# A change to a kernel

A Trainium2 kernel in Tile for eight cores. Each change is traced through the code before it is run; then its result is given, and at the end why.

## The inputs

From the reference program:

~~~python
D_MODEL = 1024
BATCH = 1
SEQ = 1024
DEPTH = 1
GRID_W = 64
CTX_LEN = 256
D_MIX = D_MODEL
D_SSM = D_MIX // 2
SSM_HEADDIM = 64
SSM_HEADS = D_SSM // SSM_HEADDIM
SSM_STATE = 128
SSM_GROUPS = 2
SSM_CONV = 5
SSD_CHUNK = 128
XBC_DIM = D_SSM + 2 * SSM_GROUPS * SSM_STATE
D_CONV = D_MIX - D_SSM
CONV_WIDTH = 31
IN_COLS = D_SSM + XBC_DIM + 2 * SSM_HEADS + 2 * D_CONV
PEER_HEADS = 8
PEER_KEY_DIM = 256
N_KEYS = 128
N_EXPERTS = N_KEYS * N_KEYS
PEER_TOPK = 16
PEER_BLOCK = 128
EPS = 1e-6
kernel_name = "hymba_ssd_conformer_peer_dit_layer"
_first_inputs = setup_float32
~~~

The reference program's inputs, by name, type and shape, before any split over the cores:

~~~text
x: bfloat16 [1, 1024, 1024]
c: bfloat16 [1, 1024]
ctx: bfloat16 [1, 256, 1024]
c_ctx: bfloat16 [1024]
ada_w: bfloat16 [1, 1024, 6144]
ada_b: bfloat16 [1, 6144]
norm1_w: bfloat16 [1, 1024]
norm2_w: bfloat16 [1, 1024]
w_in: bfloat16 [1, 1024, 2576]
ssm_conv_w: bfloat16 [1, 5, 1024]
ssm_conv_b: bfloat16 [1, 1024]
ssm_dt_bias: bfloat16 [1, 2, 8]
ssm_a_log: bfloat16 [1, 2, 8]
ssm_d: bfloat16 [1, 8]
ssm_norm_w: bfloat16 [1, 512]
cfm_conv_w: bfloat16 [1, 31, 512]
cfm_conv_b: bfloat16 [1, 512]
cfm_ln_w: bfloat16 [1, 512]
cfm_ln_b: bfloat16 [1, 512]
w_out: bfloat16 [1, 1024, 1024]
peer_wq: bfloat16 [1, 1024, 2048]
peer_subkeys: bfloat16 [1, 8, 2, 128, 128]
peer_u: bfloat16 [1, 16384, 1024]
peer_v: bfloat16 [1, 16384, 1024]
final_norm_w: bfloat16 [1024]
~~~

## The kernel

This version passes the check below. Parts that the changes do not touch are left out, as marked.

~~~python
import numpy as np
import ml_dtypes
import concourse.bass as bass
import concourse.tile as tile
from concourse import mybir
BF = mybir.dt.bfloat16
F32 = mybir.dt.float32
I32 = mybir.dt.int32
AF = mybir.ActivationFunctionType
OP = mybir.AluOpType
AX = mybir.AxisListType
RG = [list(range(8))]
CAND = [16 // (a + 1) for a in range(8)]
NC = 50
def input_shard_spec():
    ax = ("core_a", "core_b", "hbm")
    return {
        "ada_w": (None, None, ax),
        "ada_b": (None, ax),
        "peer_u": (None, ax, None),
        "peer_v": (None, ax, None),
    }
# ... lines 23 to 47 left out
def kernel(tc, ins, outs):
    nc = tc.nc
    V, S, G, PE, SP = nc.vector, nc.scalar, nc.gpsimd, nc.tensor, nc.sync
    UNQ = nc.scalar
# ... lines 52 to 59 left out
    with es:
        C = es.enter_context(tc.sbuf_pool(name="const", bufs=1))
        PS = es.enter_context(tc.psum_pool(name="ps", bufs=1))
        P = es.enter_context(tc.sbuf_pool(name="persist", bufs=1))
        def bank(shape, dtype=F32, name="bank", tag="b"):
            return PS.tile(shape, dtype, name=name, tag=tag, bufs=4 if tag == "b" else 2)
        def mm(o, l, r, start, stop):
            PE.matmul(o, l, r, start=start, stop=stop)
        segs, cur = {}, [None, 0]
        def seg(name):
            ins_ = nc.cur_bb.bb.instructions
            if cur[0] is not None:
                segs.setdefault(cur[0], []).extend(ins_[cur[1]:])
            cur[0], cur[1] = name, len(ins_)
        def order(eng, *names, ready=False):
            et = eng.engine
            skip = () if ready else tc._collective_ready_signals
            ls = [[i for i in segs[n] if i.engine == et and i.name not in skip] for n in names]
            ls = [x for x in ls if x]
            for a, b in zip(ls, ls[1:]):
                for i in b:
                    for k in a:
                        tc.add_manual_dep(i, k.name, mybir.DependencyInfo(mybir.DependencyClass.NoSync, mybir.DependencyReason.DATA),
                                          reason="order")
        uid = [0]
        def rsqrt(s0, s1, r, eps):
            uid[0] += 1
            u = uid[0]
            v, y, t = (W.tile([128, 1], F32, name=f"r{c}{u}", tag=f"r{c}1") for c in "vyt")
            V.tensor_scalar(v[r], s0, s1, eps, OP.add, OP.add)
            V.tensor_scalar(y[r].bitcast(I32), v[r].bitcast(I32), -0.5, float(0x5F3759DF), OP.mult, OP.add)
            for _ in range(2):
                V.tensor_tensor(t[r], y[r], y[r], OP.mult)
                V.scalar_tensor_tensor(t[r], t[r], -0.5, v[r], OP.mult, OP.mult)
                V.scalar_tensor_tensor(y[r], t[r], 1.5, y[r], OP.add, OP.mult)
            return y
        cb = C.tile([128, 4, 128], BF, name="cb")
        ci = C.tile([128, 180], I32, name="ci")
        cc = C.tile([128, 16], F32, name="cc")
        ident, iota_b, mskF, mskB = cb[:, 0, :], cb[:, 1, :], cb[:, 2, :], cb[:, 3, :]
        xt = P.tile([128, 1024], BF, name="xt")
        skT = P.tile([128, 16, 128], BF, name="skT")
        xo = P.tile([128, 1024], F32, name="xo")
        g2b = P.tile([128, 1024], BF, name="g2b")
        fwb = P.tile([128, 1024], BF, name="fwb")
        h2T = P.tile([128, 8, 128], BF, name="h2T")
        uvb = P.tile([128, 16384], BF, name="uvb")
        big = P.tile([128, 24576], BF, name="big")
        t16 = P.tile([128, 8192], BF, name="t16")
        late = big
# ... lines 110 to 119 left out
        M = mx.enter_context(tc.sbuf_pool(name="mixer", bufs=1))
        W = mx.enter_context(tc.sbuf_pool(name="work", bufs=2))
        xw = M.tile([128, 2, 512], BF, name="xw")
        xd = M.tile([128, 2, 512], BF, name="xd")
        ST = M.tile([128, 2, 8, 128], BF, name="ST")
        sc0 = M.tile([128, 128], BF, name="sc0")
        sN = M.tile([128, 128], BF, name="sN")
        sA = M.tile([128, 128], BF, name="sA")
        sB = M.tile([128, 128], BF, name="sB")
        sC = M.tile([17, 256], BF, name="sC")
        sH = M.tile([31, 256], BF, name="sH")
        sD = M.tile([16, 128], BF, name="sD")
        V.memset(sD[:], 0.0)
        xh = W.tile([4, 1024], BF, name="xh", tag="xn", bufs=2)
        rowb = xo[:].bitcast(BF)[0:1, 0:1728]
        srow = M.tile([1, 40], BF, name="srow")
        w_out = M.tile([128, 8, 1024], BF, name="w_out")
# ... lines 137 to 153 left out
        G.dma_start(srow[:, 0:16], ins["ssm_dt_bias"][0].rearrange("a b -> (a b)").unsqueeze(0))
        G.dma_start(srow[:, 16:32], ins["ssm_a_log"][0].rearrange("a b -> (a b)").unsqueeze(0))
        G.dma_start(srow[:, 32:40], ins["ssm_d"][:])
        G.dma_start(rowb[:, 0:1024], ins["ssm_conv_b"][:])
# ... lines 158 to 166 left out
        smT = C.tile([128, 50], F32, name="smT")
        ctT = C.tile([128, 22], F32, name="ctT")
        pt = bank([128, 1024], BF)
        PE.transpose(pt[:, 0:22], sc0[0:22, :], cb[0:22, 0, 0:22])
        V.tensor_copy(ctT[:], pt[:, 0:22])
        th = W.tile([128, 16], F32, name="th_c")
        sc2 = C.tile([128, 2, 8], BF, name="sc2")
# ... lines 174 to 181 left out
        modm = C.tile([128, 6, 2], F32, name="modm")
        moda = C.tile([128, 8, 12], F32, name="moda")
        V.scalar_tensor_tensor(modm[:], pa[:, 0:12].rearrange("p (i c) -> p i c", c=2), 0.5,
                               ctT[:, 16:22].unsqueeze(2).to_broadcast([128, 6, 2]), OP.mult, OP.add)
        hp.__exit__(None, None, None)
        V.tensor_copy(w_x[0:1, 2:6:2, 0], modm[0:1, 0])
        SP.dma_start(w_x[:, 2:4], wv[:, 2:4, 512:1552])
        SP.dma_start(w_x[:, 4:8], wv[:, 4:8, 512:1552])
        def prs(o, ss, eps, V=V):
            p, n = o.shape
            v = W.tile([128, 2], F32, name="pv_", bufs=3)
            V.tensor_scalar(v[0:p, 0:n], ss, eps, None, OP.add)
            quake(o, v[0:p, 0:n], V)
        def quake(o, v, V=V):
            p, n = o.shape
            t = W.tile([128, 2], F32, name="pt_", bufs=3)[0:p, 0:n]
# ... lines 198 to 207 left out
        ssx = C.tile([128, 8], F32, name="ssx")
        rsx = C.tile([128, 8], F32, name="rsx")
        xn = W.tile([128, 1024], BF, name="xn", tag="xn", bufs=2)
        junk = W.tile([128, 1024], BF, name="junk", bufs=1)
# ... lines 212 to 215 left out
        for k in range(8):
            PE.transpose(pxs[k // 4][:, k % 4, :], xn[:, k * 128:(k + 1) * 128], ident)
        junk = W.tile([128, 1024], BF, name="junk", bufs=1)
        S.activation(junk[0:4], xh[:], AF.Square, accum_out=ssx[0:4, 1:2])
        prs(rsx[0:4, 1:2], ssx[0:4, 1:2], 1024e-6)
        xnh = W.tile([4, 1024], BF, name="xnh", tag="xn", bufs=2)
        V.tensor_scalar(xnh[:], xh[:], rsx[0:4, 1:2], 32.0, OP.mult, OP.mult)
        ph = bank([128, 8, 4], BF, name="ph")
        for k in range(8):
            PE.transpose(ph[:, k, :], xnh[:, k * 128:(k + 1) * 128], cb[0:4, 0, 0:4])
        for q in range(2):
            junk = W.tile([128, 1024], BF, name="junk", bufs=1)
# ... lines 228 to 233 left out
        mod = moda[:].rearrange("p r (i c) -> p (r i) c", c=2)
        pt = bank([128, 1024], BF)
        PE.transpose(pt[:, 0:8], sN[0:8, :], cb[0:8, 0, 0:8])
        n1T = C.tile([128, 8], F32, name="n1T")
        V.tensor_copy(n1T[:], pt[:, 0:8])
        cvT = C.tile([128, 112], F32, name="cvT")
        pt = bank([128, 1024], BF, tag="v")
        PE.transpose(pt[:, 0:40], sB[0:40, :], cb[0:40, 0, 0:40])
        V.tensor_scalar(cvT[:, 0:40], pt[:, 0:40], 0.5, None, OP.mult)
        for j in range(8):
            for k in range(5):
                w1 = cvT[:, k * 8 + j:k * 8 + j + 1]
                if k % 3 == 1:
                    S.activation(dgx[:, j, k], ident, AF.Copy, scale=w1)
                else:
                    V.tensor_scalar(dgx[:, j, k], ident, w1, None, OP.mult)
        pt = bank([128, 1024], BF, tag="u")
        for j in range(2):
            PE.transpose(pt[:, j * 32:j * 32 + 31], sH[:, j * 128:(j + 1) * 128], cb[0:31, 0, 0:31])
        V.tensor_scalar(cvT[:, 40:102].rearrange("p (j k) -> p j k", j=2), pt[:, 0:64].rearrange("p (j k) -> p j k", j=2)[:, :, 0:31], 0.5, None, OP.mult)
        pt = bank([128, 1024], BF, tag="u")
        PE.transpose(pt[:, 0:10], sD[0:10, :], cb[0:10, 0, 0:10])
        V.tensor_scalar(cvT[:, 102:112], pt[:, 0:10], 0.5, None, OP.mult)
        dgc = M.tile([128, 2, 5, 128], BF, name="dgc")
        vvT = C.tile([128, 34], F32, name="vvT")
        pt = bank([128, 1024], BF, tag="u")
        for j in range(2):
            PE.transpose(pt[:, j * 32:j * 32 + 17], sC[:, j * 128:(j + 1) * 128], cb[0:17, 0, 0:17])
        V.tensor_scalar(vvT[:].rearrange("p (j k) -> p j k", j=2), pt[:, 0:64].rearrange("p (j k) -> p j k", j=2)[:, :, 0:17], 0.5, None, OP.mult)
        hlf2 = C.tile([1, 128], BF, name="hlf2")
        one1 = C.tile([35, 128], BF, name="one1")
        hlf1 = C.tile([1, 128], BF, name="hlf1")
        V.memset(hlf1[:], 0.5)
        V.memset(one1[:], 1.0)
        cf = C.tile([128, 5, 128], F32, name="cf")
        triF, triB, sGT, sLT, ones32 = (cf[:, q, :] for q in range(5))
        neg = C.tile([128, 2, 128], BF, name="neg")
# ... lines 271 to 277 left out
        zp = M.tile([128, 2, 18, 64], BF, name="uva")
        V.memset(zp[:, :, 0], 0.0)
        V.memset(zp[:, :, 17], 0.0)
        uph = M.tile([128, 2, 2, 94], BF, name="uph")
        V.memset(uph[:], 0.0)
        xcT = M.tile([128, 2, 260], BF, name="xcT")
        V.memset(xcT[:, :, 0:2], 0.0)
        V.memset(xcT[:, :, 258:260], 0.0)
        pr = bank([128, 512], name="prow")
        mm(pr[:, 0:40], one1[0:1], srow[:], True, True)
        abc = C.tile([128, 16], F32, name="abc")
        dbc = C.tile([128, 8], F32, name="dbc")
# ... lines 290 to 292 left out
        ws1 = C.tile([128, 2, 8], F32, name="ws1")
# ... lines 294 to 303 left out
        uns = [W.tile([128, 1024], BF, name="un", bufs=3) for _ in range(3)]
# ... lines 305 to 316 left out
        SP.dma_start(ci[:], d_i[:])
        def diags(dst, src, lo, hi, n):
            for o in range(lo, hi, n):
                m = min(n, hi - o)
                G.tensor_tensor(dst[:, o:o + m], ident.unsqueeze(1).to_broadcast([128, m, 128]),
                                src[:, o:o + m].unsqueeze(2).to_broadcast([128, m, 128]), OP.mult)
        dgc2 = dgc[:].rearrange("p a b c -> p (a b) c")
        G.tensor_copy(dgc2[0:1, 0:10, 0], moda[0:1, 0, 0:10])
# ... lines 325 to 329 left out
        hT = M.tile([128, 8, 132], BF, name="hT")
        seg('hT')
        for k in range(8):
            if k < 4:
                V.tensor_scalar(hT[:, k, 2:130], pxs[0][:, k], ws1[:, 0, k:k + 1], mod[:, k, 0:1], OP.mult, OP.add)
            else:
                S.activation(hT[:, k, 2:130], pxs[1][:, k - 4], AF.Identity, bias=mod[:, k, 0:1], scale=ws1[:, 0, k:k + 1])
        hh = W.tile([128, 8, 4], F32, name="hh", bufs=1)
        V.tensor_tensor(hh[:], ph[:], ws1[:, 0].unsqueeze(2).to_broadcast([128, 8, 4]), OP.mult)
        V.tensor_tensor(hh[:], hh[:], mod[:, 0:8, 0:1].to_broadcast([128, 8, 4]), OP.add)
        V.tensor_scalar(hT[:, :, 0:2], hh[:, :, 0:2], cc[:, 0:1], None, OP.mult)
        V.tensor_scalar(hT[:, :, 130:132], hh[:, :, 2:4], cc[:, 1:2], None, OP.mult)
# ... lines 342 to 346 left out
        for q in range(2):
# ... lines 348 to 350 left out
            xc = W.tile([128, 1024], BF, name="xc", tag="xn", bufs=2)
# ... lines 352 to 354 left out
            for k in range(8):
                PE.transpose(pc[:, k, :], xc[:, k * 128:(k + 1) * 128], ident)
            seg(None)
            pcx.append(pc)
# ... lines 359 to 362 left out
        g1b = M.tile([128, 1024], BF, name="g1b")
        modf = C.tile([128, 16], BF, name="modf")
        V.tensor_copy(modf[:, 0:8], mod[:, 16:24, 0])
        V.tensor_copy(modf[:, 8:16], mod[:, 40:48, 0])
        seg("g1b")
        for w, dst in ((0, g1b),):
            for q in range(2):
                p = bank([128, 512], name="pgb2", tag="u")
                for k in range(4):
                    mm(p[:, k * 128:(k + 1) * 128], modf[:, w + q * 4 + k:w + q * 4 + k + 1].to_broadcast([128, 128]), ident, True, True)
                S.copy(dst[:, q * 512:(q + 1) * 512], p[:])
        seg(None)
        hp.__exit__(None, None, None)
        hp = tc.high_priority(offset=6000)
        hp.__enter__()
        def softplus(o, ps, n):
            ab_ = W.tile([128, 32], F32, name="spa")
            u = W.tile([128, 32], F32, name="spu")
            y = W.tile([128, 32], F32, name="spy")
            e = W.tile([128, 32], F32, name="spe")
            f = W.tile([128, 32], F32, name="spf")
# ... lines 384 to 396 left out
        pd = bank([128, 512], name="pdt", tag="v")
        mm(pd[:, 0:16], one1[0:1], srow[:, 0:16], True, False)
        for k in range(8):
            mm(pd[:, 0:16], hT[:, k, 2:130], w_x[:, k, 1024:1040], False, k == 7)
        xbT = M.tile([128, 8, 132], BF, name="xbT")
        for j0 in (0, 3, 6):
# ... lines 403 to 405 left out
            for kh, j in [(kh, j) for kh in range(2) for j in range(n)]:
                for k in range(kh * 4, kh * 4 + 4):
                    c0 = (j0 + j) * 128
                    mm(pb[:, j * 132:(j + 1) * 132], w_x[:, k, c0:c0 + 128], hT[:, k, :],
                       k == 0 and j == 0, k == 7 and j == n - 1)
            seg(None)
            o = xbT[:, j0:j0 + n, :].rearrange("p a b -> p (a b)")
            (S.copy if j0 == 3 else V.tensor_copy)(o, pb[:, 0:n * 132])
            if j0 == 0:
                dt = C.tile([128, 16], F32, name="dt")
                ac = C.tile([128, 16], F32, name="ac")
                softplus(dt[:], pd[:, 0:16], 16)
                V.tensor_tensor(ac[:], dt[:], abc[:], OP.mult)
                pk = bank([128, 512], name="pcum", tag="v")
                mm(pk[:, 0:8], triF, ac[:, 0:8], True, True)
                mm(pk[:, 8:16], triB, ac[:, 8:16], True, True)
                mm(pk[:, 16:32], ones32, ac[:], True, True)
                acum = C.tile([128, 32], F32, name="acum")
                nac = C.tile([128, 16], F32, name="nac")
                V.tensor_copy(acum[:], pk[:, 0:32])
                V.tensor_scalar(nac[:], acum[:, 0:16], -1.0, None, OP.mult)
                stm = M.tile([128, 8, 132], BF, name="stm")
                ets = C.tile([128, 16], F32, name="ets")
                eac = C.tile([128, 16], F32, name="eac")
                wst = C.tile([128, 16], F32, name="wst")
                t3 = W.tile([128, 16], F32, name="t3", bufs=1)
# ... lines 432 to 436 left out
        def silu2(o, ps, n, tag="th512"):
            t = W.tile([128, 384 if tag == "thc" else 512], F32, name="ths", tag=tag, bufs=1 if tag == "thc" else 2)
            S.activation(t[:, 0:n], ps, AF.Tanh)
            V.scalar_tensor_tensor(o, t[:, 0:n], 1.0, ps, OP.add, OP.mult)
        def conv_t(src, j0, nj, t0, o):
            p = bank([128, 512], name="pcv")
            mm(p[:, 0:nj * 128], hlf1[:], rowb[:, j0 * 128:(j0 + nj) * 128], True, False)
            for j in range(nj):
                for k in range(5):
                    mm(p[:, j * 128:(j + 1) * 128], src[:, j0 + j, t0 + k:t0 + k + 128], dgx[:, j0 + j, k], False, j == nj - 1 and k == 4)
            silu2(o, p[:, 0:nj * 128], nj * 128)
        xs = M.tile([128, 512], BF, name="xs")
        Bn = M.tile([128, 256], BF, name="Bn")
        BCT = M.tile([128, 4, 128], BF, name="BCT")
        conv_t(xbT, 4, 2, 0, Bn[:])
        conv_t(xbT, 0, 4, 0, xs[:])
        def hb(ap):
            return ap.unsqueeze(2).to_broadcast([128, 8, 64])
        v3 = lambda ap: ap.rearrange("p (h c) -> p h c", c=64)
        V.tensor_copy(stm[:, :, 128:132].bitcast(F32), ets[:].rearrange("p (d h) -> p h d", d=2))
        for d in range(2):
            V.tensor_tensor(v3(xw[:, d]), v3(xs[:]), hb(wst[:, d * 8:d * 8 + 8]), OP.mult)
            p = bank([128, 512], name="pst")
            for g in range(2):
                mm(p[:, g * 256:(g + 1) * 256], Bn[:, g * 128:(g + 1) * 128], xw[:, d, g * 256:(g + 1) * 256], True, True)
            (V.tensor_copy if d == 1 else S.copy)(stm[:, :, d * 64:(d + 1) * 64], p[:].rearrange("p (h c) -> p h c", c=64))
        hp.__exit__(None, None, None)
        wo = ins["w_out"][0].rearrange("(k p) c -> p k c", p=128)
# ... lines 465 to 469 left out
        sk = M.tile([128, 16, 128], BF, name="sk")
        rcv = M.tile([128, 8, 132], BF, name="rcv")
# ... lines 472 to 475 left out
        pcr = bank([128, 512], name="pcr", tag="v")
        mm(pcr[0:8, 0:128], ac[:, 0:8], triF, True, True)
        mm(pcr[0:8, 128:256], ac[:, 8:16], triB, True, True)
        cr = fwb[:].bitcast(F32)[0:8, 0:256]
        cqs = [sC[0:8], sH[0:8], fwb[0:8, 512:768]]
        S.copy(cr, pcr[0:8, 0:256])
        for i in range(3):
            cq = cqs[i]
# ... lines 484 to 489 left out
        pt = bank([128, 1024], BF, tag="u")
        PE.transpose(pt[:, 0:20], sA[0:20, :], cb[0:20, 0, 0:20])
        V.tensor_copy(smT[:, 0:8], pt[:, 0:8])
        lnh = C.tile([128, 12], F32, name="lnh")
        V.tensor_scalar(lnh[:], pt[:, 8:20], 0.5, None, OP.mult)
        catT = M.tile([128, 8, 128], BF, name="catT")
        hp = tc.high_priority(offset=3000)
        hp.__enter__()
        for q in range(2):
            for k in range(8):
                o = hcT[:, k, q * 128:(q + 1) * 128]
                if q == 0:
                    V.tensor_scalar(o, pcx[q][:, k], ws1[:, 1, k:k + 1], mod[:, k, 1:2], OP.mult, OP.add)
                else:
                    S.activation(o, pcx[q][:, k], AF.Identity, bias=mod[:, k, 1:2], scale=ws1[:, 1, k:k + 1])
        pd = bank([128, 512], name="pdc", tag="v")
        for q in range(2):
            o = pd[:, q * 16:(q + 1) * 16]
            mm(o, one1[0:1], srow[:, 0:16], True, False)
            for k in range(8):
                mm(o, hcT[:, k, q * 128:(q + 1) * 128], w_x[:, k, 1024:1040], False, k == 7)
        dtc = C.tile([128, 2, 16], F32, name="dtc")
        acc = C.tile([128, 2, 16], F32, name="acc")
        softplus(dtc[:].rearrange("p a b -> p (a b)"), pd[:, 0:32], 32)
        V.tensor_tensor(acc[:], dtc[:], abc[:].unsqueeze(1).to_broadcast([128, 2, 16]), OP.mult)
        pk = bank([128, 512], name="pcumc", tag="v")
        mm(pk[:, 0:8], sGT, acc[:, 0, 0:8], True, False)
        mm(pk[:, 0:8], ones32, acc[:, 1, 0:8], False, True)
        mm(pk[:, 8:16], sLT, acc[:, 0, 8:16], True, True)
        mm(pk[:, 16:24], sGT, acc[:, 1, 0:8], True, True)
        mm(pk[:, 24:32], sLT, acc[:, 1, 8:16], True, False)
        mm(pk[:, 24:32], ones32, acc[:, 0, 8:16], False, True)
        wsc = C.tile([128, 4, 8], F32, name="wsc")
        wc = C.tile([128, 4], F32, name="wc")
        seg('wsc')
        S.activation(wsc[:].rearrange("p a b -> p (a b)"), pk[:, 0:32], AF.Exp)
        V.tensor_tensor(wsc[:], wsc[:], dtc[:].rearrange("p a (d h) -> p (a d) h", d=2), OP.mult)
        V.tensor_tensor(wsc[:], wsc[:], cc[:, 2:10].unsqueeze(1).to_broadcast([128, 4, 8]), OP.mult)
        V.tensor_reduce(wc[:], wsc[:], AX.X, OP.add)
        seg(None)
# ... lines 530 to 534 left out
        for j, m in ((0, 128), (1, 64)):
            for k in range(8):
                mm(pxc[0:m, j], w_c[:, k, j * 128:j * 128 + m], hcT[:, k], k == 0, k == 7)
            (V.tensor_copy if j == 0 else S.copy)(xcT[0:m, j, 2:258], pxc[0:m, j])
        p = bank([128, 512], name="pcvc")
        for q in range(2):
            o = q * 192
            mm(p[:, o:o + 192], hlf1[:], rowb[:, 1536:1728], True, False)
            for k in range(5):
                mm(p[:, o:o + 128], xcT[:, 0, q * 128 + k:q * 128 + k + 128], dgc[:, 0, k], False, False)
            for k in range(5):
                mm(p[:, o + 128:o + 192], xcT[0:64, 1, q * 128 + k:q * 128 + k + 128], dgc[0:64, 1, k, 0:64], False, k == 4)
        xbc = M.tile([128, 2, 192], BF, name="xbc")
# ... lines 548 to 550 left out
        xwc = M.tile([128, 2, 2, 64], BF, name="xwc")
# ... lines 552 to 554 left out
        snd = M.tile([128, 8, 2, 64], BF, name="snd")
# ... lines 556 to 570 left out
        thg = W.tile([128, 512], F32, name="thg", tag="thg", bufs=1)
        um = M.tile([128, 2, 128], BF, name="um")
# ... lines 573 to 601 left out
        sin = M.tile([128, 8, 2, 64], BF, name="sin")
# ... lines 603 to 610 left out
        for n in range(16):
            V.tensor_scalar(dgv[:, n], ident, vvT[:, n:n + 1], None, OP.mult)
        seg(None)
        UT = [k3(u) for u in UTs]
        id2 = M.tile([128, 128], BF, name="id2")
        def put(e, un, eng, ident=ident):
            p = bank([128, 8, 128], BF, name="put", tag="u")
            for k in range(8):
                PE.transpose(p[:, k], un[:, k * 128:(k + 1) * 128], ident)
            (S.copy if eng == 0 else V.tensor_copy)(UT[e], p[:])
        def un_load(q, un, e):
            q.dma_start(un, ins["peer_u"][0, e * 128:(e + 1) * 128, :])
        seg("xd")
        for d in range(2):
            V.tensor_tensor(v3(xd[:, d]), v3(xs[:]), hb(dt[:, d * 8:d * 8 + 8]), OP.mult)
        y0 = fwb[:].bitcast(F32)
        V.tensor_tensor(v3(y0), v3(xs[:]), hb(dbc[:]), OP.mult)
        seg(None)
        for k in range(8):
            seg("fold0" if k < 1 else "fold")
            for q in range(2):
                G.tensor_tensor(w_out[:, k, q * 512:(q + 1) * 512], w_out[:, k, q * 512:(q + 1) * 512], g1b[:, q * 512:(q + 1) * 512], OP.mult)
# ... lines 633 to 636 left out
        for d in range(2):
            for q in range(2):
                p = bank([128, 4, 128], name="prb")
                mm(p[:], one1[32:35], rw[:, q * 4:q * 4 + 4, d * 128:(d + 1) * 128], True, False)
                mm(p[:], ident, neg[:, d].unsqueeze(1).to_broadcast([128, 4, 128]), False, True)
                for h in range(4):
                    c = d * 8 + q * 4 + h
# ... lines 644 to 650 left out
        thz = W.tile([128, 512], F32, name="thz", tag="th512")
        zs = M.tile([128, 512], BF, name="zs")
# ... lines 653 to 657 left out
        for j in range(4):
            o = p[:, j * 128:(j + 1) * 128]
            mm(o, rowb[:, (4 + j) * 128:(5 + j) * 128], hlf2[:], True, False)
            for k in range(5):
                mm(o, dgx[:, 4 + j, k], xbT[:, 4 + j, k:k + 128], False, k == 4)
# ... lines 663 to 666 left out
        for g in range(2):
            mm(pbc[:, g * 128:(g + 1) * 128], BCT[:, g], BCT[:, 2 + g], True, True)
        BC = M.tile([128, 2, 128], BF, name="BC")
        S.copy(BC[:].rearrange("p g l -> p (g l)"), pbc[:, 0:256])
        for d in range(2):
            for q in range(2):
                V.tensor_tensor(ST[:, d, q * 4:q * 4 + 4], ST[:, d, q * 4:q * 4 + 4], BC[:, q].unsqueeze(1).to_broadcast([128, 4, 128]), OP.mult)
        seg(None)
        seg('pyd')
        ez = M.tile([128, 2, 512], BF, name="ez")
# ... lines 677 to 699 left out
        with tc.high_priority(offset=4000):
            seg('poff')
            for d in range(2):
# ... lines 703 to 705 left out
                yt = W.tile([128, 512], F32, name="yt", tag="th512")
# ... lines 707 to 711 left out
            ssg = C.tile([128, 2], F32, name="ssg")
            rg = C.tile([128, 2], F32, name="rg")
            for g in range(2):
                junk = W.tile([128, 1024], BF, name="junk", bufs=1)
# ... lines 716 to 723 left out
            for j in range(4):
                PE.transpose(pgt[:, j], gn[:, j * 128:(j + 1) * 128], ident)
            V.tensor_tensor(catT[:, 0:4], pgt[:], lnh[:, 8:12].unsqueeze(2).to_broadcast([128, 4, 128]), OP.mult)
            seg(None)
        pcf = bank([128, 512], name="pcf", tag="v")
# ... lines 729 to 734 left out
        seg('pcf')
        mm(pcf[:], one1[0:1], rowb[:, 1024:1536], True, False)
        cvh = M.tile([128, 256], BF, name="cvh")
        V.tensor_copy(cvh[:], pch[:].rearrange("p a b c -> p (a b c)"))
        for j in range(2):
            mm(pcf[:, j * 128:(j + 1) * 128], cvh[:, j * 128:(j + 1) * 128], ident, False, False)
        for j in range(2):
            for k in range(17):
                mm(pcf[:, 256 + j * 128:384 + j * 128], zp[:, j, k:k + 2, :], dgv[:, j * 17 + k], False, j == 1 and k == 16)
        seg(None)
        seg('ln')
        st = W.tile([128, 6], F32, name="bnst")
        mv = W.tile([128, 2], F32, name="mv")
        rl = W.tile([128, 1], F32, name="rl")
# ... lines 749 to 758 left out
        for j in range(4):
            PE.transpose(plt[:, j], ln[:, j * 128:(j + 1) * 128], ident)
        seg(None)
        seg('lt')
        lt = W.tile([128, 4, 128], F32, name="lt", tag="th512")
        ltt = W.tile([128, 4, 128], F32, name="ltt", tag="th512")
# ... lines 765 to 770 left out
        ws2 = C.tile([128, 8], F32, name="ws2")
# ... lines 772 to 778 left out
        with tc.high_priority(offset=-1000):
            for i, e in enumerate((3, 4, 5, 11, 12, 13, 14, 15)):
                seg("put1" if i < 2 else "pt%d" % e)
                put(e, lu[i], 0 if i < 2 else i % 2)
            seg(None)
        seg("ring")
        ring = [W.tile([128, 1024], BF, name="un", bufs=3) for _ in range(3)]
# ... lines 786 to 789 left out
        for q in range(2):
            seg("pops%d" % q)
            p = bank([128, 512], name="pop")
            sl = slice(q * 512, (q + 1) * 512)
            mm(p[:], ident, xt[:, sl], True, False)
            for k in (0, 1, 2, 3):
                mm(p[:], catT[:, k], w_out[:, k, sl], False, False)
            pops.append(p)
        seg(None)
        with tc.high_priority(offset=4000):
            ss2 = C.tile([128, 4], F32, name="ss2")
            seg('popc')
            for q in range(2):
                p = pops[q]
                sl = slice(q * 512, (q + 1) * 512)
                for k in (4, 5, 6, 7):
                    mm(p[:], catT[:, k], w_out[:, k, sl], False, k == 7)
                junk = W.tile([128, 1024], BF, name="junk", bufs=1)
                S.activation(junk[:, 0:512], p[:], AF.Square, accum_out=ss2[:, q:q + 1])
# ... lines 809 to 812 left out
            xn2 = W.tile([128, 1024], BF, name="xn2", tag="xn", bufs=2)
# ... lines 814 to 816 left out
            for k in range(8):
                PE.transpose(ph2[k // 4][:, k % 4, :], xn2[:, k * 128:(k + 1) * 128], ident)
            for k in range(8):
                if k < 4:
                    V.tensor_scalar(h2T[:, k], ph2[0][:, k], ws2[:, k:k + 1], mod[:, 24 + k, 0:1], OP.mult, OP.add)
                else:
                    S.activation(h2T[:, k], ph2[1][:, k - 4], AF.Identity, bias=mod[:, 24 + k, 0:1], scale=ws2[:, k:k + 1])
            for q in range(2):
# ... lines 825 to 833 left out
        V.tensor_copy(id2[0:1, 0:8], h2T[0:1, :, 0])
        V.tensor_copy(id2[:], ident)
        with tc.high_priority(offset=0):
            for q in range(2):
                seg("psk%d" % q)
                p = bank([128, 8, 128], BF, name="psk", tag="u")
                for k in range(8):
                    PE.transpose(p[:, k], sk[:, q * 8 + k], id2[:])
                S.copy(skT[:, q * 8:(q + 1) * 8], p[:])
                seg(None)
        with tc.high_priority(offset=0):
# ... lines 845 to 848 left out
        for e in (9, 10):
            un = W.tile([128, 1024], BF, name="un", bufs=3)
# ... lines 851 to 855 left out
        R = es.enter_context(tc.sbuf_pool(name="peer", bufs=1, reuse_waits="tile"))
        W = es.enter_context(tc.sbuf_pool(name="work2", bufs=2, reuse_waits="tile"))
        qT = R.tile([128, 16, 128], BF, name="qT", tag="qi")
        for m in range(4):
# ... lines 860 to 865 left out
            seg(None)
            (V.tensor_copy if m % 2 == 0 else S.copy)(qT[:, m * 4:m * 4 + 4], p[:])
        order(V, "hT", "xc")
        order(PE, "pxb0", "pc", "pxb3")
        order(V, "dgv", "rec")
        order(V, "xd", "um", "rec", "pz", "pbct", "pbc", "pyd", "poff", "bn", "gn", "n2")
        order(PE, "ctx2", "phc")
        order(PE, "ctx2", "prb", "pz", "pbct", "pch0", "pbc", "pch1", "pyd", "poff", "pcf", "put0", "pgt", "pops0", "plt", "pops1", "popc", "put1", "n2")
        order(S, "ctx2", "um", "prb")
        order(S, "wsc", "prb")
        order(S, "gn", "put0", "lt", "popc", "put1", "n2")
        order(SP, "rw", "wol", "lv", "sk", "wq", "ring")
        order(G, "fold0", "c2", "c4", "fold")
        order(G, "c4", "c5", ready=True)
        fill = ["pt%d" % e for e in (5, 11, 12, 13, 14, 15)] + ["psk0", "psk1"] + ["pt%d" % e for e in (6, 7, 8, 9, 10)]
        seq = ["n2"]
        for i in range(16):
            seq += ["q%d" % i] + fill[i:i + 1]
        order(PE, *seq)
        order(S, "n2", "pt5")
        order(V, "n2", "pt11")
        sv = R.tile([128, 16, 16], F32, name="sv")
        for m in range(4):
            p = bank([128, 4, 128], name="psc")
            for i in range(4):
                mm(p[:, i], qT[:, m * 4 + i], skT[:, m * 4 + i], True, True)
            pk_ = W.tile([128, 4, 128], I32, name="spk", bufs=1)
            V.scalar_tensor_tensor(pk_[:], p[:].bitcast(I32), -128, ci[:, 0:128].unsqueeze(1).to_broadcast([128, 4, 128]),
                                   OP.bitwise_and, OP.bitwise_or)
            for i in range(4):
                x = pk_[:, i].bitcast(F32)
                a = m * 4 + i
                tm = W.tile([128, 128], F32, name="tm", bufs=4)
                V.max(sv[:, a, 0:8], x)
                V.match_replace(tm[:], sv[:, a, 0:8], x, -3.0e38)
                V.max(sv[:, a, 8:16], tm[:])
        ii = R.tile([128, 256], I32, name="ii")
        i12 = R.tile([128, 8, 2, 16], BF, name="i12")
        V.tensor_scalar(ii[:], sv[:].rearrange("p a b -> p (a b)").bitcast(I32), 127, None, OP.bitwise_and)
        V.tensor_copy(i12[:].rearrange("p a b c -> p (a b c)"), ii[:])
        cand = R.tile([128, 8, NC], F32, name="cand")
        s4 = sv[:].rearrange("p (h q) k -> p h q k", q=2)
        off = 0
        for a in range(8):
            n = CAND[a]
            V.tensor_tensor(cand[:, :, off:off + n], s4[:, :, 0, a:a + 1].to_broadcast([128, 8, n]), s4[:, :, 1, 0:n], OP.add)
            off += n
        V.tensor_tensor(cand[:, :, off:off + 8], s4[:, :, 0, 8:16], s4[:, :, 1, 0:1].to_broadcast([128, 8, 8]), OP.add)
        cp = R.tile([128, 8, NC], I32, name="cp")
        V.scalar_tensor_tensor(cp[:], cand[:].bitcast(I32), -256, ci[:, 128:128 + NC].unsqueeze(1).to_broadcast([128, 8, NC]),
                               OP.bitwise_and, OP.bitwise_or)
        best = R.tile([128, 8, 16], F32, name="best")
        for h in range(8):
            x = cp[:, h].bitcast(F32)
            tm = W.tile([128, NC], F32, name="tm2", bufs=4)
            V.max(best[:, h, 0:8], x)
            V.match_replace(tm[:], best[:, h, 0:8], x, -3.0e38)
            V.max(best[:, h, 8:16], tm[:])
        gt = R.tile([128, 8, 16], F32, name="gt")
        gs = R.tile([128, 8], F32, name="gs")
        V.tensor_tensor(gt[:], best[:], best[:, :, 0:1].to_broadcast([128, 8, 16]), OP.subtract)
        S.activation(gt[:], gt[:], AF.Exp)
        V.tensor_reduce(gs[:], gt[:], AX.X, OP.add)
        V.reciprocal(gs[:], gs[:])
        trp = R.tile([128, 3, 128], BF, name="trp")
        V.tensor_tensor(trp[:, 2].rearrange("p (h k) -> p h k", h=8), gt[:], gs[:].unsqueeze(2).to_broadcast([128, 8, 16]), OP.mult)
        ab = R.tile([128, 2, 128], I32, name="ab")
        abf = R.tile([128, 2, 128], BF, name="abf")
# ... lines 934 to 936 left out
        V.tensor_copy(abf[:], ab[:])
        e4 = [late[:, 16384 + q * 2048:16384 + (q + 1) * 2048] for q in range(4)]
        ia = late[:, 0:2048].rearrange("p (a m) -> p a m", a=16)
        G.tensor_copy(ia, iota_b[:, 0:16].unsqueeze(2).to_broadcast([128, 16, 128]))
        iot = R.tile([128, 128, 16], BF, name="iot", tag="qi")
        for q in range(2):
            x = e4[2 + q].rearrange("p (a h k) -> p a h k", a=16, h=8)
            G.tensor_copy(x, i12[:, :, q, :].rearrange("p h a -> p a h").unsqueeze(3).to_broadcast([128, 16, 8, 16]))
        G.tensor_copy(iot[:], iota_b.unsqueeze(2).to_broadcast([128, 128, 16]))
        for q in range(2):
            oh = e4[q].rearrange("p (a m) -> p a m", a=16)
            V.tensor_tensor(oh, abf[:, q].unsqueeze(1).to_broadcast([128, 16, 128]), ia, OP.is_equal)
            V.tensor_tensor(oh, oh, e4[2 + q].rearrange("p (a m) -> p a m", a=16), OP.mult)
            for n in (8, 4, 2):
                V.tensor_tensor(oh[:, 0:n], oh[:, 0:n], oh[:, n:2 * n], OP.add)
            V.tensor_tensor(trp[:, q], oh[:, 0], oh[:, 1], OP.add)
        ptr = bank([128, 3, 128], BF, name="ptr")
        for q in range(3):
            PE.transpose(ptr[:, q], trp[:, q], ident)
        trT = R.tile([128, 3, 128], BF, name="trT")
        V.tensor_copy(trT[:], ptr[:])
        Gr = []
        for j in range(4):
            gsn = late[:, (j % 2) * 4096:(j % 2 + 1) * 4096].rearrange("p (i t) -> p i t", t=32)
            for q in range(2):
                e1 = e4[q * 2].rearrange("p (i t) -> p i t", t=16)
                e2 = e4[q * 2 + 1].rearrange("p (i t) -> p i t", t=16)
                tb = lambda w: trT[:, w, j * 32 + q * 16:j * 32 + q * 16 + 16].unsqueeze(1).to_broadcast([128, 128, 16])
                V.tensor_tensor(e1, iot[:], tb(0), OP.is_equal)
                V.tensor_tensor(e2, iot[:], tb(1), OP.is_equal)
                V.tensor_tensor(e2, e2, tb(2), OP.mult)
                for b in range(4):
                    p = bank([128, 4, 128], name="pG")
                    for t in range(4):
                        mm(p[:, t], e2[:, :, b * 4 + t], e1[:, :, b * 4 + t], True, True)
                    t0 = q * 16 + b * 4
                    S.copy(gsn[:, :, t0:t0 + 4].rearrange("p i t -> p t i"), p[:])
            gr = R.tile([128, 8, 512], BF, name=f"gr{j}")
            Gr.append(gr)
            with tc.collective(replica_groups=RG, shared_outs=[gr[:]], sems=1) as cj:
                nj = cj.remote_dma_broadcast_einops(gr[:], gsn.rearrange("p (s i) t -> p s (i t)", s=8), remote_sem=cj.sems[0],
                                                    rearrange="R p S f -> S p R f")
                cj.wait_inc(cj.sems[0], nj, acquire=[gr[:]])
        A = R.tile([128, 16, 8, 128], BF, name="A")
        UO = (0, 1, 2, 3, 4, 5, 11, 12, 13, 14, 15, 6, 7, 8, 9, 10)
        for e in UO:
            for hf in range(2):
                p = bank([128, 512], name="pu", tag="u")
                for k in range(8):
                    mm(p[:].rearrange("p (r t) -> p r t", r=4), UT[e][:, k], h2a[:, hf * 4:hf * 4 + 4, k, :], k == 0, k == 7)
                S.activation(A[:, e, hf * 4:hf * 4 + 4, :], p[:].rearrange("p (r t) -> p r t", r=4), AF.Gelu)
        for w, dst in ((8, g2b),):
            for q in range(2):
                p = bank([128, 512], name="pgb2", tag="u")
                for k in range(4):
                    mm(p[:, k * 128:(k + 1) * 128], modf[:, w + q * 4 + k:w + q * 4 + k + 1].to_broadcast([128, 128]), ident, True, True)
                S.copy(dst[:, q * 512:(q + 1) * 512], p[:])
        Vt = []
        for e in UO:
            SP.dma_start(UTs[e], ins["peer_v"][0, e * 128:(e + 1) * 128, :])
        Vt = UTs
        SP.dma_start(fwb[:], ins["final_norm_w"][:].partition_broadcast(128))
        G.tensor_scalar(fwb[:], fwb[:], 32.0, None, OP.mult)
        fin = late[:, 8192:16384].rearrange("p (r d) -> p r d", r=8)
        yo = xo
        so = R.tile([128, 1024], BF, name="so")
        ssf = R.tile([128, 2], F32, name="ssf")
        ov = out[0].rearrange("(r j t) d -> j t r d", j=4, t=32)
        def thalf(j, rj, q):
            r = slice(32 * j, 32 * j + 32)
            sl = slice(q * 512, (q + 1) * 512)
            x = rj[:, :, q * 128:(q + 1) * 128]
            seg(f"ts{j}{q}")
            for n in (4, 2):
                V.tensor_tensor(x[:, 0:n], x[:, 0:n], x[:, n:2 * n], OP.add)
            seg(None)
        def tmul(j, rj, q):
            r = slice(32 * j, 32 * j + 32)
            sl = slice(q * 512, (q + 1) * 512)
            x = rj[:, :, q * 128:(q + 1) * 128]
            seg(f"tp{j}{q}")
            p = bank([128, 512], name="pfin")
            for d in range(4):
                for s in range(2):
                    PE.matmul(p[r, d * 128:(d + 1) * 128], x[:, s, d * 32:(d + 1) * 32], ident,
                              start=s == 0, stop=s == 1, tile_position=(0, 32 * j))
            seg(f"tm{j}{q}")
            V.tensor_tensor(p[r], p[r], g2b[r, sl], OP.mult)
            V.tensor_tensor(yo[r, sl], p[r], xo[r, sl], OP.add)
            S.activation(so[r, sl], yo[r, sl], AF.Square, accum_out=ssf[r, q:q + 1])
            seg(None)
        def tend(j):
            r = slice(32 * j, 32 * j + 32)
            seg(f"te{j}")
            rf = rsqrt(ssf[r, 0:1], ssf[r, 1:2], r, 1024e-6)
            V.scalar_tensor_tensor(so[r], yo[r], rf[r, 0:1], fwb[r], OP.mult, OP.mult)
            seg(f"ag{j}")
            with tc.collective(replica_groups=RG, shared_outs=[fin[r]], sems=1, stream="ag") as cj:
                nj = cj.remote_dma_broadcast_einops(fin[r], so[r], remote_sem=cj.sems[0], repeat="R p f -> S p R f")
                cj.wait_inc(cj.sems[0], nj, acquire=[fin[r]])
            seg(None)
            SP.dma_start(ov[j], fin[r])
        def a2a(j, h, lo, hi):
            sj = e4[j % 2].rearrange("p (r f) -> p r f", r=8)[:, :, lo:hi]
            rj = e4[2 + j % 2].rearrange("p (r f) -> p r f", r=8)[:, :, lo:hi]
            seg(f"a2a{j}{h}")
            with tc.collective(replica_groups=RG, shared_outs=[rj], sems=1, stream=f"a2a{h}") as cj:
                nj = cj.remote_dma_broadcast_einops(rj, sj, remote_sem=cj.sems[0], rearrange="R p S f -> S p R f")
                cj.wait_inc(cj.sems[0], nj, acquire=[rj])
            seg(None)
        RJ = [e4[2 + j % 2].rearrange("p (r f) -> p r f", r=8) for j in range(4)]
        for j in range(4):
            ga = Gr[j][:].rearrange("p r (i t) -> p r i t", t=32)
            seg(f"ga{j}")
            for lo, hi in ((0, 6), (11, 16), (6, 9), (9, 11)):
                V.tensor_tensor(ga[:, :, lo:hi], ga[:, :, lo:hi], A[:, lo:hi, :, j * 32:(j + 1) * 32].rearrange("p i r t -> p r i t"), OP.mult)
            seg(None)
            sj = e4[j % 2].rearrange("p (r d t) -> p r d t", r=8, t=32)
            for d in range(0, 8, 2):
                if d == 6 and j:
                    for q in range(2):
                        thalf(j - 1, RJ[j - 1], q)
                    for q in range(2):
                        tmul(j - 1, RJ[j - 1], q)
                    tend(j - 1)
                    if j == 3:
                        thalf(3, RJ[3], 0)
                seg(f"v{j}{d}")
                p = bank([128, 2, 8, 32], name="pv", tag="u")
                for dd in range(2):
                    for e in UO:
                        mm(p[:, dd], Vt[e][:, (d + dd) * 128:(d + dd + 1) * 128], ga[:, :, e, :], e == 0, e == UO[-1])
                seg(f"ev{j}{d}")
                (S.copy if d % 4 == 0 else V.tensor_copy)(sj[:, :, d:d + 2, :].rearrange("p r d t -> p d r t"), p[:])
                seg(None)
                if j == 3 and d == 2:
                    a2a(3, 0, 0, 128)
            if j < 3:
                a2a(j, 0, 0, 256)
            else:
                a2a(3, 1, 128, 256)
        tmul(3, RJ[3], 0)
        thalf(3, RJ[3], 1)
        tmul(3, RJ[3], 1)
        tend(3)
        for j in range(1, 4):
            order(PE, f"v{j}4", f"tp{j - 1}0", f"tp{j - 1}1", f"v{j}6")
            order(V, f"ev{j}2", f"ts{j - 1}0", f"ts{j - 1}1", f"tm{j - 1}0", f"tm{j - 1}1", f"te{j - 1}", *(["ts30"] if j == 3 else []), f"ev{j}6")
            order(G, f"ag{j - 1}", f"a2a{j}{j // 3}")
        order(PE, "v36", "tp30")
        order(V, "ev36", "tm30", "ts31", "tm31")
~~~

## The check

Each version is built for the chip and then run in the instruction-level simulator with its race detector on. The run must end, and the outputs must be finite and agree with the reference within bounds. A version can fail by a data race, a semaphore race, a deadlock, NaN or inf, wrong values, a read of memory that it has not written, or a refusal by the build. The simulator fills memory that was never written with NaN and refuses most reads of bytes that still belong to an earlier tile. Tile gives a tile its slot at its first write; tiles of one tag take their slots in the order in which the code first writes them, while other ready work may be reordered; a deadlock over slots is found when the kernel is built.

## Change 1, to the kernel above

~~~diff
--- before.py
+++ after.py
@@ -985,12 +985,8 @@
                 for k in range(8):
                     mm(p[:].rearrange("p (r t) -> p r t", r=4), UT[e][:, k], h2a[:, hf * 4:hf * 4 + 4, k, :], k == 0, k == 7)
                 S.activation(A[:, e, hf * 4:hf * 4 + 4, :], p[:].rearrange("p (r t) -> p r t", r=4), AF.Gelu)
-        for w, dst in ((8, g2b),):
-            for q in range(2):
-                p = bank([128, 512], name="pgb2", tag="u")
-                for k in range(4):
-                    mm(p[:, k * 128:(k + 1) * 128], modf[:, w + q * 4 + k:w + q * 4 + k + 1].to_broadcast([128, 128]), ident, True, True)
-                S.copy(dst[:, q * 512:(q + 1) * 512], p[:])
+        G.tensor_tensor(g2b[:].rearrange("p (k c) -> p k c", c=128), ident.unsqueeze(1).to_broadcast([128, 8, 128]),
+                        modf[:, 8:16].unsqueeze(2).to_broadcast([128, 8, 128]), OP.mult)
         Vt = []
         for e in UO:
             SP.dma_start(UTs[e], ins["peer_v"][0, e * 128:(e + 1) * 128, :])
@@ -999,8 +995,11 @@
         G.tensor_scalar(fwb[:], fwb[:], 32.0, None, OP.mult)
         fin = late[:, 8192:16384].rearrange("p (r d) -> p r d", r=8)
         yo = xo
+        yf = late[:, 0:2048].bitcast(F32)
         so = R.tile([128, 1024], BF, name="so")
         ssf = R.tile([128, 2], F32, name="ssf")
+        mh = R.tile([128, 1], F32, name="mh")
+        G.memset(mh[:], -0.5)
         ov = out[0].rearrange("(r j t) d -> j t r d", j=4, t=32)
         def thalf(j, rj, q):
             r = slice(32 * j, 32 * j + 32)
@@ -1018,18 +1017,21 @@
             p = bank([128, 512], name="pfin")
             for d in range(4):
                 for s in range(2):
-                    PE.matmul(p[r, d * 128:(d + 1) * 128], x[:, s, d * 32:(d + 1) * 32], ident,
+                    PE.matmul(p[r, d * 128:(d + 1) * 128], x[:, s, d * 32:(d + 1) * 32], g2b[:, (4 * q + d) * 128:(4 * q + d + 1) * 128],
                               start=s == 0, stop=s == 1, tile_position=(0, 32 * j))
             seg(f"tm{j}{q}")
-            V.tensor_tensor(p[r], p[r], g2b[r, sl], OP.mult)
             V.tensor_tensor(yo[r, sl], p[r], xo[r, sl], OP.add)
             S.activation(so[r, sl], yo[r, sl], AF.Square, accum_out=ssf[r, q:q + 1])
+            V.tensor_tensor(yf[r, sl], yo[r, sl], fwb[r, sl], OP.mult)
+            if q == 0:
+                V.tensor_scalar(ssf[r, 0:1], ssf[r, 0:1], 1024e-6, None, OP.add)
             seg(None)
         def tend(j):
             r = slice(32 * j, 32 * j + 32)
             seg(f"te{j}")
-            rf = rsqrt(ssf[r, 0:1], ssf[r, 1:2], r, 1024e-6)
-            V.scalar_tensor_tensor(so[r], yo[r], rf[r, 0:1], fwb[r], OP.mult, OP.mult)
+            G.tensor_scalar(ssf[r, 1:2], ssf[r, 1:2], ssf[r, 0:1], None, OP.add)
+            G.tensor_tensor(ssf[r, 1:2], ssf[r, 1:2], mh[r], OP.pow)
+            V.tensor_scalar(so[r], yf[r], ssf[r, 1:2], None, OP.mult)
             seg(f"ag{j}")
             with tc.collective(replica_groups=RG, shared_outs=[fin[r]], sems=1, stream="ag") as cj:
                 nj = cj.remote_dma_broadcast_einops(fin[r], so[r], remote_sem=cj.sems[0], repeat="R p f -> S p R f")
@@ -1067,7 +1069,7 @@
                     for e in UO:
                         mm(p[:, dd], Vt[e][:, (d + dd) * 128:(d + dd + 1) * 128], ga[:, :, e, :], e == 0, e == UO[-1])
                 seg(f"ev{j}{d}")
-                (S.copy if d % 4 == 0 else V.tensor_copy)(sj[:, :, d:d + 2, :].rearrange("p r d t -> p d r t"), p[:])
+                (S.copy if d % 4 == 0 or j == 3 and d == 6 else V.tensor_copy)(sj[:, :, d:d + 2, :].rearrange("p r d t -> p d r t"), p[:])
                 seg(None)
                 if j == 3 and d == 2:
                     a2a(3, 0, 0, 128)
@@ -1081,7 +1083,8 @@
         tend(3)
         for j in range(1, 4):
             order(PE, f"v{j}4", f"tp{j - 1}0", f"tp{j - 1}1", f"v{j}6")
-            order(V, f"ev{j}2", f"ts{j - 1}0", f"ts{j - 1}1", f"tm{j - 1}0", f"tm{j - 1}1", f"te{j - 1}", *(["ts30"] if j == 3 else []), f"ev{j}6")
+            order(V, f"ev{j}2", f"ts{j - 1}0", f"ts{j - 1}1", f"tm{j - 1}0", f"tm{j - 1}1", *(["ts30"] if j == 3 else []), f"te{j - 1}", *([f"ev{j}6"] if j < 3 else []))
             order(G, f"ag{j - 1}", f"a2a{j}{j // 3}")
         order(PE, "v36", "tp30")
-        order(V, "ev36", "tm30", "ts31", "tm31")
+        order(S, "tm20", "tm21", "ev36")
+        order(V, "te2", "tm30", "ts31", "tm31")
~~~

### Trace

1. The diff, hunk by hunk.
 - Gate: the `pgb2` loop for `g2b` (two tag "u" banks, eight matmuls, two S copies) becomes one G multiply of `ident` and `modf[:, 8:16]` into `g2b`.
 - Buffers: new `yf = late[:, 0:2048].bitcast(F32)`, new R tile `mh` [128,1] F32 and its G memset.
 - `tmul`: rhs `ident` becomes a 128-column block of `g2b`; the PSUM multiply goes; a V product into `yf` and, at q 0, an epsilon add on `ssf[r, 0:1]` come in.
 - `tend`: `rsqrt` and its final product become a G add, a G pow and a V multiply.
 - Evacuation: `ev36` moves from V to S.
 - Orders: for j = 3, `ts30` moves before `te2`; `ev36` leaves the V chain; new S chain `tm20, tm21, ev36`; last V chain begins at `te2`.

2. Is the new `g2b` the right operand? Block k holds `ident[p, c] * modf[p, 8+k]`, a diagonal matrix. TensorE computes lhsT.T @ rhs, per the Trainium skill's page on TensorE, so `p[t, c]` = sum over s of `x[c, s, t] * modf[c, 8+k]`. The old code built `modf[c, 8+k]` on every row and multiplied afterwards. For q = 0, d = 0, k is 0; for q = 1, d = 3, k is 7, output column 512 + 384 + c = 7*128 + c. The indices agree. Both operands are BF, as before; the diagonal holds the same bf16 gate, and the sum stays in fp32.

3. Shapes and engine. `ident.unsqueeze(1)` gives [128,8,128], `modf` broadcasts its last dimension, and the output view splits 1024 as 8 by 128. All are SBUF, so G may touch them. `modf[:, 8:16]` was written by `V.tensor_copy(modf[:, 8:16], mod[:, 40:48, 0])`, in pool C, which stays open.

4. PSUM groups in `tmul`. For each d, s = 0 starts and s = 1 stops before the next d starts. The next start clears bits over bank and quadrant, but the previous group is finished. The order of starts is unchanged. The add reads `p[r]` with only one PSUM input and writes SBUF. The two removed "u" tiles had their own S copies, which go with them; the next "u" tile, `pv`, then follows the last `pu` in the rotation, and its Gelu reader remains.

5. Who else owns `late[:, 0:2048]`? `ia` used it, then `gsn` for j = 0 and 2 (columns 0 to 4095). Remote writes target `gr`, `fin` at columns 8192 to 16383, and `rj` in `e4` at 16384 upward. No peer writes columns 0 to 2047. The remaining old access is the send that reads `gsn` of j = 2. It is a traced read of the same tile, and the first `yf` write comes after it in the trace, so a write-after-read dependency is made. Could UT rows be there? `gsn` is written before the `A` loop reads UT, so those columns cannot hold live UT. Size: 2048 BF is 1024 F32, the width of `yf`.

6. Is every `yf` byte written before it is read? `tmul(j, ., 0)` fills columns 0 to 511 of rows r, `tmul(j, ., 1)` columns 512 to 1023; `tend(j)` then reads `yf[r]`. j = 0, 1, 2 run both in the loop; j = 3 runs them after it. All closed. `fwb` has been scaled by 32 by the traced G instruction before.

7. Does the norm have the same value? Formerly y = (s0 + s1 + 1024e-6)^-0.5, times `yo`, times `fwb`. Now q = 0 adds 1024e-6 to column 0 after its accumulation; G adds column 0 to column 1; pow with -0.5 follows; V multiplies `yf = yo*fwb`. Column 0 gets epsilon once per row group, since each j has its own rows. The base is positive, so no NaN. The S write of column 1 and the V update of column 0 touch different words.

8. Is the G arithmetic legal? `ssf[r, 0:1]` is a [32,1] fp32 pointer scalar, `mh[r]` a [32,1] fp32 tensor with the same start partition, written by the memset. Whether tensor_tensor with `OP.pow` is accepted on G, the Trainium skill does not say. The use of a tensor exponent on G is a form that needs the pow in the Q7 software, not a PSUM port or a cast. This stays as residual risk. G to G and G to V dependencies run through `ssf`, so Tile supplies the waits.

9. Space. `mh` adds one 4-byte column. No remaining printed tail call uses `rsqrt`, so its three tags with two buffers leave the second W pool. Growth is none or tiny.

10. `ev36` on S. The expression groups as `d % 4 == 0 or (j == 3 and d == 6)`. Reading PSUM fp32 and writing bf16 SBUF is the form `ev30` uses. Segments named in the orders exist: `tm20`, `tm21` contain an S activation each, `ev36` one S copy, and `te2` one V instruction.

11. Do the order edges close a cycle? V for j = 3: ev32, ts20, ts21, tm20, tm21, ts30, te2, tm30, ts31, tm31. ts30 needs a2a30, which needs ev30 (S) and ev32 (V), both earlier. te2's G part needs tm20 and tm21 only. ag2 needs te2; a2a31 comes after ag2 on G and needs ev34, ev36 on S; ev36 needs v36, which follows tp21 on PE, and S's tm21, which needs V's tm21. ts31 needs a2a31. tm30 needs tp30, which needs v36 and ts30. No arrow points back.

12. te2 is traced before ts30, yet must now follow it. Could ts30 depend on anything traced after te2? Between them lies ag2, writing `fin[r]` in the same tile `big`. ts30 touches `e4[3]`, columns 22528 upward; `fin` ends at 16384, `yf` at 2048. The bytes are disjoint, so there is no data edge unless tracking were coarser than the printed views. Edges against trace order already occur: `popc` before `put1` in the passing orders, where `put1` is traced first. Slots: ts30 allocates no tile.

13. Across cores: te2 now waits for a2a30 from all peers. Each peer's a2a30 waits for its own ev32 and the ready signal for `rj`, freed by tp10 long before. If G runs te2's add ahead of a2a30's send, it waits only for tm21, which needs a2a20 and local work. ag2 itself follows ts30 and therefore a2a30 locally. No ring of waits forms.

14. Bank slots: `pv` v34 reuses v30's slot (ev30, S), v36 reuses v32's (ev32, V). `pfin` takes tag "b" with four slots; tp30 and tp31 reuse banks whose readers have no wait on them. The S chain puts tm21 before ev36, and nothing of tm21 needs ev36.

15. Weighing: the arithmetic, indices and lifetimes close. The riskiest new access is `yf` on old `gsn` bytes, closed by the traced send of `gsn` and by `fin` starting at column 8192. What remains is the acceptance of pow on G and the backward edge te2 after ts30. The forecast is that the version will pass.

Verdict before the run: it passes the check (chance of passing: 79 in 100).

### Result

The version passed the check.

## Why change 1 passed

A near version was refused by the build:

~~~text
AssertionError: tensor_scalar on nc.gpsimd: op0=add and op1=pow must each be one of bypass, add, subtract, mult, max, min, is_equal, is_gt, is_ge, is_le, is_lt, the Pool engine's TENSOR_SCALAR op set (neuron-cc: NCC_IXCG966 "Instruction engine check failed (Pool)"; a bit-vector op pair is a Vector-engine-only form there, NCC_IBIR766). not_equal and the bit-vector ops run on nc.vector.tensor_scalar; divide, pow, mod and abs_max on neither engine's tensor_scalar
~~~

From that version to this one:

~~~diff
--- before.py
+++ after.py
@@ -999,4 +999,6 @@
         so = R.tile([128, 1024], BF, name="so")
         ssf = R.tile([128, 2], F32, name="ssf")
+        mh = R.tile([128, 1], F32, name="mh")
+        G.memset(mh[:], -0.5)
         ov = out[0].rearrange("(r j t) d -> j t r d", j=4, t=32)
         def thalf(j, rj, q):
@@ -1028,5 +1030,6 @@
             r = slice(32 * j, 32 * j + 32)
             seg(f"te{j}")
-            G.tensor_scalar(ssf[r, 1:2], ssf[r, 1:2], ssf[r, 0:1], -0.5, OP.add, OP.pow)
+            G.tensor_scalar(ssf[r, 1:2], ssf[r, 1:2], ssf[r, 0:1], None, OP.add)
+            G.tensor_tensor(ssf[r, 1:2], ssf[r, 1:2], mh[r], OP.pow)
             V.tensor_scalar(so[r], yf[r], ssf[r, 1:2], None, OP.mult)
             seg(f"ag{j}")
~~~

The place most likely to break is the power on Pool in `tend`. The near version computed the sum and the power in one instruction: `G.tensor_scalar(ssf[r, 1:2], ssf[r, 1:2], ssf[r, 0:1], -0.5, OP.add, OP.pow)`. The build refused it. Its message gives the rule: both ops of a `tensor_scalar` on Pool must be in a listed set, which contains add but not pow, and pow is in neither engine's `tensor_scalar`.

This version leaves add alone in `tensor_scalar`. It moves the power to `G.tensor_tensor(ssf[r, 1:2], ssf[r, 1:2], mh[r], OP.pow)`, whose exponent comes from `mh`, filled by `G.memset(mh[:], -0.5)`. The build and the simulator accept that form.

The value also holds. `V.tensor_scalar(ssf[r, 0:1], ssf[r, 0:1], 1024e-6, None, OP.add)` runs at q 0 only, so epsilon enters once per row group, and the base is a sum of squares plus epsilon.

`yf` takes the first 2048 columns of `late`, written again only after the send of `gsn` for j = 2, which is traced earlier. `fin` starts at column 8192, so no later remote write meets it. Behaviour on a chip is not run.

The trace in hindsight. The forecast was right. Step 8 found the deciding place but left it open: whether `OP.pow` is accepted on G. The result settles that for build and simulator; its words that the form "needs the pow in the Q7 software" were a guess.

Step 5 is loose rather than false in one value: it puts "`rj` in `e4` at 16384 upward". `rj` is `e4[2 + j % 2]`, so it starts at 20480; 16384 is where `e4[0]`, used by `sj`, starts. The conclusion about columns 0 to 2047 stands.

The recounts of the `g2b` blocks, the `pv` slots, `ts30` at 22528 and the order chains hold. The pass also settles the doubt of step 12: `te2` after `ts30` builds without deadlock.

To carry over. When scalar arithmetic moves to Pool, check each op against the op set of that very instruction form: pow was refused in `tensor_scalar` and accepted in `tensor_tensor` with a tile of exponents.
